# A change to a kernel

A Trainium2 kernel in Tile for eight cores. Each change is traced through the code before it is run; then its result is given, and at the end why.

## The inputs

From the reference program:

~~~python
D_MODEL = 1024
BATCH = 1
SEQ = 1024
DEPTH = 1
HEAD_DIM = 64
A_HEADS = 8
A_WIDTH = A_HEADS * HEAD_DIM
B_HEADS = 8
B_WIDTH = B_HEADS * HEAD_DIM
B_KV = 2
B_HPG = B_HEADS // B_KV
KV_W = B_KV * HEAD_DIM
N_GATES = B_HEADS * 3
CHUNK = 128
L_CMP = 32
STRIDE_CMP = 16
CMP_HIDDEN = 256
L_SEL = 64
N_SEL = 16
WIN = 512
Q_BLOCK = 128
ROPE_THETA = 10000.0
N_GROUPS = 4
EXPERTS_PER_GROUP = 4
N_EXPERTS = N_GROUPS * EXPERTS_PER_GROUP
TOP_K_IN_GROUP = 2
D_FF_EXPERT = 512
D_PLE = 256
EPS = 1e-6
NEG = -1e30
FORCE = 1e6
OFF_Q = 2 * A_WIDTH
OFF_KV = OFF_Q + B_WIDTH
OFF_GATE = OFF_KV + 6 * KV_W
D_IN = OFF_GATE + N_GATES
kernel_name = 'hymba_gmlp_nsa_hiermoe_ple'
~~~

The reference program's inputs, by name, type and shape, before any split over the cores:

~~~text
x: bfloat16 [1, 1024, 1024]
p: bfloat16 [1, 1, 1024, 256]
norm_mix: bfloat16 [1, 1024]
w_in: bfloat16 [1, 1024, 2328]
gmlp_v_norm: bfloat16 [1, 512]
gmlp_w_s: bfloat16 [1, 8, 128, 128]
gmlp_b_s: bfloat16 [1, 8, 128]
cmp_pe_k: bfloat16 [1, 32, 64]
cmp_w1_k: bfloat16 [1, 2048, 256]
cmp_w2_k: bfloat16 [1, 256, 64]
cmp_pe_v: bfloat16 [1, 32, 64]
cmp_w1_v: bfloat16 [1, 2048, 256]
cmp_w2_v: bfloat16 [1, 256, 64]
out_norm_a: bfloat16 [1, 512]
out_norm_b: bfloat16 [1, 512]
w_o: bfloat16 [1, 1024, 1024]
norm_moe: bfloat16 [1, 1024]
router_group: bfloat16 [1, 1024, 4]
router_expert: bfloat16 [1, 1024, 16]
moe_w_gate: bfloat16 [1, 16, 1024, 512]
moe_w_up: bfloat16 [1, 16, 1024, 512]
moe_w_down: bfloat16 [1, 16, 512, 1024]
norm_ple: bfloat16 [1, 1024]
w_ple_proj: bfloat16 [1, 256, 1024]
w_ple_gate: bfloat16 [1, 1024, 1024]
norm_final: bfloat16 [1024]
~~~

## The kernel

This version passes the check below. Lines that stand in the diff are not repeated here, as marked.

~~~python
import numpy as np
import ml_dtypes
import concourse.bass as bass
from concourse import mybir
F32 = mybir.dt.float32
F16 = mybir.dt.float16
BF = mybir.dt.bfloat16
ACT = mybir.ActivationFunctionType
ALU = mybir.AluOpType
AX = mybir.AxisListType
# ... lines 11 to 16 stand in the diff
        "p": (None, None, c8, None),
        "gmlp_v_norm": (None, c8),
        "gmlp_w_s": (None, c8, None, None),
        "gmlp_b_s": (None, c8, None),
        "moe_w_gate": (None, None, None, c8),
        "moe_w_up": (None, None, None, c8),
        "moe_w_down": (None, None, c8, None),
    }
def _consts():
    P = 128
    ident = np.eye(P, dtype=np.float32)
    f16 = {}
    f16["ident"] = ident
    A = np.zeros((P, 64), np.float32)
    B = np.zeros((P, 64), np.float32)
    for m in range(64):
        A[m, m] = 1.0
        if m < 32:
            B[m + 32, m] = -1.0
        else:
            B[m - 32, m] = 1.0
    A2 = np.roll(A, 64, axis=0)
    B2 = np.roll(B, 64, axis=0)
    f16["qA"], f16["qB"] = A * 0.125, B * 0.125
    f16["kcA"], f16["kcB"] = np.concatenate([A2, A2], 1), np.concatenate([B2, B2], 1)
    f16["ksA"], f16["ksB"] = A, B
# ... lines 43 to 49 stand in the diff
    k = np.arange(P)[None, :]
    bf["maskC"] = np.where(k <= q, 0.0, NEGV)
    bf["maskW"] = np.where(k > q, 0.0, NEGV)
    t = np.arange(1024)
    end = np.arange(63) * 16 + 31
    mc = np.where(end[None, :] <= t[:, None], 0.0, NEGV)
    mcp = np.full((1024, 64), NEGV)
    mcp[:, :63] = mc
    bf["maskP"] = mcp.reshape(8, P, 64).transpose(1, 0, 2).reshape(P, 512)
    mt = np.zeros((P, 1024))
# ... lines 60 to 85 stand in the diff
        sb = es.enter_context(tc.sbuf_pool(name="sb", bufs=1))
        wk = es.enter_context(tc.sbuf_pool(name="wk", bufs=2))
        ps = es.enter_context(tc.psum_pool(name="ps", bufs=1))
        def psA(dt=F32, shape=(128, 1024)):
            return ps.tile(list(shape), dt, tag="A", name="psA", bufs=2)
        def psB(dt=F32, shape=(128, 512)):
            return ps.tile(list(shape), dt, tag="B", name="psB", bufs=4)
        mh = sb.tile([128, 128], F32, name="mh")
        nc.gpsimd.memset(mh[:], -0.5)
        def rstd(dst, src):
            nc.vector.tensor_scalar_add(dst, src, EPS)
            nc.gpsimd.tensor_tensor(dst, dst, mh[:, 0:dst.shape[1]], ALU.pow)
        x_sb = sb.tile([128, 8, 1024], BF, name="x_sb", tag="s0")
        w_in = ins["w_in"][0].rearrange("(k p) c -> p k c", p=128)
        wFr = sb.tile([128, 8, 384], BF, name="wFr", tag="a")
        wTr = sb.tile([128, 8, 195], BF, name="wTr", tag="c")
# ... lines 102 to 108 stand in the diff
        def kb(n, rows=128):
            o, w = obf[n]
            return KB[0:rows, o:o + w]
# ... lines 112 to 117 stand in the diff
        wslice(wFr[:, :, 0:64], pid * 64 + 1024, 64)
        wslice(wFr[:, :, 64:128], kvo + 1536, 64)
        wslice(wFr[:, :, 128:192], kvo + 1536 + 2 * 128, 64)
        wslice(wFr[:, :, 192:256], kvo + 1536 + 4 * 128, 64)
        wslice(wFr[:, :, 256:320], pid * 64, 64)
        wslice(wFr[:, :, 320:384], kvo + 1536 + 128, 64)
        wslice(wTr[:, :, 0:64], pid * 64 + 512, 64)
        wslice(wTr[:, :, 64:128], kvo + 1536 + 3 * 128, 64)
        wslice(wTr[:, :, 128:192], kvo + 1536 + 5 * 128, 64)
        wslice(wTr[:, :, 192:195], pid * 3 + 2304, 3)
# ... lines 128 to 134 stand in the diff
        nc.sync.dma_start(out=bsr[:], in_=ins["gmlp_b_s"][0])
        gvb = sb.tile([128, 64], BF, name="gvb")
        nc.sync.dma_start(out=gvb[:], in_=ins["gmlp_v_norm"][0:1, :].to_broadcast([128, 64]))
        w1t = sb.tile([128, 2, 16, 256], BF, name="w1t", tag="s3")
        w1 = {"k": w1t[:, 0], "v": w1t[:, 1]}
        w2 = {}
        peT = {}
        for kv in "kv":
            t = sb.tile([16, 128], BF, name="pe" + kv)
            nc.sync.dma_start(out=t[:], in_=ins["cmp_pe_" + kv][0].rearrange("(l two) d -> l (two d)", two=2))
            peT[kv] = t
            nc.sync.dma_start(out=w1[kv], in_=ins["cmp_w1_" + kv][0].rearrange("(l p) h -> p l h", p=128))
            w2[kv] = sb.tile([128, 2, 64], BF, name="w2" + kv)
            nc.sync.dma_start(out=w2[kv][:], in_=ins["cmp_w2_" + kv][0].rearrange("(a p) d -> p a d", p=128))
        xown = sb.tile([128, 1024], BF, name="xown")
        nc.sync.dma_start(out=xown[:], in_=ins["x"][0, bass.ds(pid * 128, 128), :])
        wor = sb.tile([128, 8, 1024], BF, name="wor", tag="s2")
        nc.sync.dma_start(out=wor[0:64], in_=ins["w_o"][0, 0:512, :].rearrange("(h d) c -> d h c", d=64))
        nc.sync.dma_start(out=wor[64:128], in_=ins["w_o"][0, 512:1024, :].rearrange("(h d) c -> d h c", d=64))
        gcat = sb.tile([128, 8], BF, name="gcat")
        with nc.allow_non_contiguous_dma("gain layout"):
            nc.sync.dma_start(out=gcat[0:64], in_=ins["out_norm_a"][0].rearrange("(h d) -> d h", d=64))
            nc.sync.dma_start(out=gcat[64:128], in_=ins["out_norm_b"][0].rearrange("(h d) -> d h", d=64))
        gmoe = sb.tile([128, 8], BF, name="gmoe")
        nc.sync.dma_start(out=gmoe[:], in_=ins["norm_moe"][0].rearrange("(p k) -> p k", k=8))
        gple = sb.tile([128, 8], BF, name="gple")
        nc.sync.dma_start(out=gple[:], in_=ins["norm_ple"][0].rearrange("(p k) -> p k", k=8))
        rr = sb.tile([128, 8, 20], BF, name="rr")
        nc.sync.dma_start(out=rr[:, :, 0:4], in_=ins["router_group"][0].rearrange("(p k) e -> p k e", k=8))
        nc.sync.dma_start(out=rr[:, :, 4:20], in_=ins["router_expert"][0].rearrange("(p k) e -> p k e", k=8))
        wF = sb.tile([128, 8, 384], F16, name="wF", tag="b")
        wT = sb.tile([128, 8, 195], F16, name="wT", tag="d")
        gm32 = sb.tile([128, 8], F32, name="gm32")
# ... lines 168 to 174 stand in the diff
        for n in range(8):
# ... lines 176 to 182 stand in the diff
                nc.tensor.transpose(pt[:, k], xn[:, k * 128:(k + 1) * 128], k16("ident"))
            nc.any.tensor_copy(xT[:, :, n * 128:(n + 1) * 128], pt[:])
        qs = sb.tile([64, 1024], F16, name="qs", tag="g")
        kcS = sb.tile([128, 1056], F16, name="kcS", tag="e")
# ... lines 187 to 196 stand in the diff
                nc.tensor.matmul(pz[:], lhsT=wF[:, k, u * 128:(u + 1) * 128],
                                 rhs=xT[:, k, half * 512:(half + 1) * 512], start=(k == 0), stop=(k == 7))
            return pz
        def rot(pz, half):
            sl = slice(half * 512, (half + 1) * 512)
            t1 = wk.tile([128, 512], F16, name="t1")
            t2 = wk.tile([128, 512], F16, name="t2")
            nc.vector.tensor_mul(t1[:], pz[:], cos[:, sl])
            nc.vector.tensor_mul(t2[:], pz[:], sin[:, sl])
            return t1, t2
        def rmm(name, t1, t2):
            A, B = k16(name + "A"), k16(name + "B")
            M = A.shape[1]
            pr = psB()
            nc.tensor.matmul(pr[0:M], lhsT=A, rhs=t1[:], start=True, stop=False)
            nc.tensor.matmul(pr[0:M], lhsT=B, rhs=t2[:], start=False, stop=True)
            return pr
        def shifted(S, half, pr):
            lo = half * 512
            nc.scalar.copy(S[0:64, lo:lo + 512], pr[0:64])
            if half == 0:
                nc.scalar.copy(S[64:128, 0:511], pr[64:128, 1:512])
            else:
                nc.scalar.copy(S[64:128, 511:1023], pr[64:128])
        for half in range(2):
            sl = slice(half * 512, (half + 1) * 512)
            pz = projF(0, half)
            t1, t2 = rot(pz, half)
            pr = rmm("q", t1, t2)
            nc.scalar.copy(qs[:, sl], pr[0:64])
            pr = rmm("kc", t1, t2)
            shifted(kcS, half, pr)
            pz = projF(1, half)
            t1, t2 = rot(pz, half)
            pr = rmm("ks", t1, t2)
            nc.scalar.copy(ks[:, sl], pr[0:64])
            pr = rmm("kw", t1, t2)
            nc.scalar.copy(kw[:, sl], pr[0:64])
            pz = projF(2, half)
            nc.scalar.activation(uT[:, sl], pz[0:64], ACT.Gelu_apprx_tanh)
            lo = half * 512
            nc.vector.tensor_copy(vcS[0:64, sl], pz[64:128])
            if half == 0:
# ... lines 240 to 247 stand in the diff
        for n in range(8):
            pz = psB()
            for k in range(8):
                nc.tensor.matmul(pz[:, 0:195], lhsT=xT[:, k, n * 128:(n + 1) * 128], rhs=wT[:, k],
                                 start=(k == 0), stop=(k == 7))
            nc.scalar.activation(vg[:, n], pz[:, 0:64], ACT.Gelu_apprx_tanh)
            nc.scalar.activation(gates[:, n], pz[:, 192:195], ACT.Tanh, scale=0.5)
            nc.vector.tensor_copy(va[:, n, :, 0:64], pz[:, 64:192].rearrange("p (b d) -> p b d", b=2))
            jv = wk.tile([128, 64], F32, name="jv")
            nc.vector.scalar_tensor_tensor(jv[:], vg[:, n], 1.0 / 512.0, vg[:, n], ALU.mult, ALU.mult,
                                           accum_out=ssv[:, n:n + 1])
        nc.vector.tensor_scalar(gates[:], gates[:], 0.5, 0.5, ALU.mult, ALU.add)
        ssall = sb.tile([128, 8, 8], F32, name="ssall")
        with tc.collective(replica_groups=GROUPS, shared_outs=[ssall[:]], sems=1) as cc:
            (recv,) = cc.sems
            cc.remote_dma_broadcast_einops(ssall[:], ssv[:], remote_sem=recv, repeat="R p f -> S p R f")
            cc.wait_inc(recv, 16, acquire=[ssall[:]])
        wgu = sb.tile([128, 2, 16, 8, 64], BF, name="wgu")
        wd = sb.tile([128, 8, 1024], BF, name="wd")
        for e in range(16):
            nc.sync.dma_start(out=wgu[:, 0, e], in_=ins["moe_w_gate"][0, e].rearrange("(p k) f -> p k f", k=8))
            nc.sync.dma_start(out=wgu[:, 1, e], in_=ins["moe_w_up"][0, e].rearrange("(p k) f -> p k f", k=8))
        for e in range(2):
            nc.sync.dma_start(out=wd[64 * e:64 * e + 64], in_=ins["moe_w_down"][0].rearrange("(pr two) f d -> two f pr d", two=2)[e])
        kc = sb.tile([64, 64], F16, name="kc")
        vc = sb.tile([64, 65], F16, name="vc")
        nc.vector.memset(vc[:, 64:65], 1.0)
        for kv, S in (("k", kcS), ("v", vcS)):
            pp = psB(BF, (128, 16))
            nc.tensor.transpose(pp[:], peT[kv][:], kb("ident", 16)[:, 0:16])
            nc.vector.tensor_copy(S[:, 1024:1056:2], pp[:])
            g = sb.tile([128, 2, 63], F16, name="gc" + kv)
            for hh in range(2):
                ph = psB(F32, (128, 65))
                for l in range(16):
                    nc.tensor.matmul(ph[:], lhsT=w1[kv][:, l, hh * 128:(hh + 1) * 128],
                                     rhs=S[:, 2 * l:2 * l + 1025:16], start=(l == 0), stop=(l == 15))
                bc = wk.tile([128, 1], F32, name="bc")
                nc.vector.tensor_copy(bc[:], ph[:, 64:65])
                nc.scalar.activation(g[:, hh], ph[:, 0:63], ACT.Gelu_apprx_tanh, bias=bc[:])
            po = psB(F32, (64, 64))
            if kv == "k":
                for hh in range(2):
                    nc.tensor.matmul(po[:, 0:63], lhsT=w2[kv][:, hh], rhs=g[:, hh], start=(hh == 0), stop=(hh == 1))
                nc.vector.tensor_copy(kc[:, 0:63], po[:, 0:63])
            else:
# ... lines 294 to 300 stand in the diff
        nc.vector.tensor_mul(wsT[:], pw[:], kb("trilT"))
# ... lines 302 to 308 stand in the diff
            pm = psB(F32, (64, 512))
# ... lines 310 to 316 stand in the diff
            qi = qs[:, i * 128:(i + 1) * 128]
            nm = wk.tile([128, 3], F32, name="nm")
            nm16 = wk.tile([128, 3], F16, name="nm16")
            j0 = max(0, i - 4)
            blocks = {0: list(range(0, i + 1)), 1: list(range(j0, i + 1))}
            for b, K in ((0, ks), (1, kw)):
                js = blocks[b]
                S = psA()
                c = 0
                w = len(js) * 128
                while c < w:
                    cw = min(512, w - c)
                    has_diag = c + cw == w
                    has_far = b == 1 and i >= 4 and c == 0
                    nc.tensor.matmul(S[:, c:c + cw], lhsT=qi, rhs=K[:, js[0] * 128 + c:js[0] * 128 + c + cw],
                                     start=True, stop=not (has_diag or has_far))
                    if has_far:
                        nc.tensor.matmul(S[:, 0:128], lhsT=kb("ident"), rhs=kb("maskW"), start=False,
                                         stop=not has_diag)
                    if has_diag:
                        nc.tensor.matmul(S[:, w - 128:w], lhsT=kb("ident"), rhs=kb("maskC"), start=False, stop=True)
                    c += cw
                nc.vector.tensor_reduce(nm[:, b:b + 1], S[:, 0:w], AX.X, ALU.max, negate=True)
            Sc = psB()
            nc.tensor.matmul(Sc[:, 0:63], lhsT=qi, rhs=kc[:, 0:63], start=True, stop=False)
            nc.tensor.matmul(Sc[:, 0:63], lhsT=kb("ident"), rhs=kb("maskP")[:, i * 64:i * 64 + 63], start=False, stop=True)
            nc.vector.tensor_reduce(nm[:, 2:3], Sc[:, 0:63], AX.X, ALU.max, negate=True)
            nc.vector.tensor_scalar_min(nm16[:], nm[:], 60000.0)
            po = psB(F32, (128, 3, 65))
# ... lines 346 to 352 stand in the diff
                    for a, j in enumerate(part):
                        o = ST[:, a * 128:(a + 1) * 128]
                        masked = j == i or (b == 1 and j == i - 4)
                        nc.tensor.matmul(o, lhsT=K[:, j * 128:(j + 1) * 128], rhs=qi, start=True, stop=False)
                        nc.tensor.matmul(o, lhsT=nb, rhs=k16("ident"), start=False, stop=not masked)
                        if masked:
                            nc.tensor.matmul(o, lhsT=kb("maskC" if j == i else "maskW"), rhs=kb("ident"),
                                             start=False, stop=True)
                    nc.scalar.activation(PT[:, c:c + len(part)], ST[:, 0:len(part) * 128].rearrange("p (a q) -> p a q", q=128), ACT.Exp)
                for a, j in enumerate(js):
                    nc.tensor.matmul(po[:, b], lhsT=PT[:, a], rhs=va[:, j, b], start=(a == 0), stop=(a == len(js) - 1))
            STc = psB()
            nc.tensor.matmul(STc[0:63, 0:128], lhsT=kc[:, 0:63], rhs=qi, start=True, stop=False)
            nc.tensor.matmul(STc[0:63, 0:128], lhsT=nm16[:, 2:3].to_broadcast([128, 63]), rhs=k16("ident"), start=False, stop=False)
            nc.tensor.matmul(STc[0:63, 0:128], lhsT=kb("ident", 63)[:, 0:63], rhs=kb("maskPT", 63)[:, i * 128:(i + 1) * 128], start=False, stop=True)
            PTc = wk.tile([64, 128], F16, name="PTc")
            nc.scalar.activation(PTc[0:63], STc[0:63, 0:128], ACT.Exp)
            nc.tensor.matmul(po[:, 2], lhsT=PTc[0:63], rhs=vc[0:63], start=True, stop=True)
            co = wk.tile([128, 3], F32, name="co")
            nc.vector.tensor_scalar_max(co[:], po[:, :, 64], 1e-30)
            nc.vector.reciprocal(co[:], co[:])
            nc.vector.tensor_mul(co[:, 0:2], co[:, 0:2], gates[:, i, 1:3])
            nc.vector.tensor_mul(co[:, 2:3], co[:, 2:3], gates[:, i, 0:1])
            oa_ = wk.tile([128, 64], F32, name="oa_")
            oq = wk.tile([128, 64], F16, name="oq")
            nc.vector.tensor_scalar_mul(oa_[:], po[:, 0, 0:64], co[:, 0:1])
            nc.vector.scalar_tensor_tensor(oa_[:], po[:, 1, 0:64], co[:, 1:2], oa_[:], ALU.mult, ALU.add)
            nc.vector.scalar_tensor_tensor(oq[:], po[:, 2, 0:64], co[:, 2:3], oa_[:], ALU.mult, ALU.add)
            pt = psB(F16, (128, 128))
            nc.tensor.transpose(pt[64:128], oq[:], k16("ident"))
# ... lines 383 to 395 stand in the diff
                                           rearrange="R p S f -> S p R f")
# ... lines 397 to 419 stand in the diff
            ss = sb.tile([128, 1], F32, name="ss" + nm_)
            rs = sb.tile([128, 1], F32, name="rs" + nm_)
            junk = wk.tile([128, 1024], BF, name="junk")
            nc.scalar.activation(junk[:], src, ACT.Square, scale=1.0 / 32.0, accum_out=ss[:])
            rstd(rs[:], ss[:])
            return rs
        rs1 = norm_rstd(h32[:], "h")
        hn = sb.tile([128, 1024], F32, name="hn", tag="f0")
        nc.vector.tensor_scalar_mul(hn[:], h32[:], rs1[:])
        hnT32 = sb.tile([128, 8, 128], F32, name="hnT32", tag="f1")
        gmo32 = sb.tile([128, 8], F32, name="gmo32")
# ... lines 431 to 445 stand in the diff
        pL = psB(F32, (128, 20))
        for k in range(8):
            nc.tensor.matmul(pL[:], lhsT=hnT32[:, k], rhs=rr32[:, k], start=(k == 0), stop=(k == 7))
        lg = sb.tile([128, 20], F32, name="lg")
        nc.vector.tensor_copy(lg[:], pL[:])
        gm = sb.tile([128, 1], F32, name="gm")
        nc.vector.tensor_reduce(gm[:], lg[:, 0:4], AX.X, ALU.max)
        ngm = sb.tile([128, 1], F32, name="ngm")
        nc.vector.tensor_scalar_mul(ngm[:], gm[:], -1.0)
# ... lines 455 to 462 stand in the diff
        m8 = sb.tile([128, 8], F32, name="m8")
        lmf = lm[:].rearrange("p a b -> p (a b)")
        nc.vector.max(m8[:], lmf)
        nm1 = sb.tile([128, 1], F32, name="nm1")
        nc.vector.tensor_scalar_mul(nm1[:], m8[:, 0:1], -1.0)
        ee = sb.tile([128, 16], F32, name="ee")
        nc.scalar.activation(ee[:], lmf, ACT.Exp, bias=nm1[:])
        cm = sb.tile([128, 16], F32, name="cm")
        s2 = sb.tile([128, 1], F32, name="s2")
# ... lines 472 to 511 stand in the diff
            nc.tensor.transpose(pq[:, a], pown[:, a * 128:(a + 1) * 128], kb("ident"))
        pTt = sb.tile([128, 2, 128], BF, name="pTt")
        nc.vector.tensor_copy(pTt[:], pq[:])
        pp = psA()
        for half in range(2):
            for a in range(2):
                nc.tensor.matmul(pp[:, half * 512:(half + 1) * 512], lhsT=pTt[:, a], rhs=wpp[:, a, half * 512:(half + 1) * 512],
                                 start=(a == 0), stop=(a == 1))
# ... lines 520 to 528 stand in the diff
        rs2 = norm_rstd(h2[:], "p")
        hp = sb.tile([128, 1024], BF, name="hp", tag="c")
        nc.vector.tensor_scalar_mul(hp[:], h2[:], rs2[:])
        pT2 = psB(BF, (128, 8, 128))
        for k in range(8):
            nc.tensor.transpose(pT2[:, k], hp[:, k::8], kb("ident"))
        hpT = sb.tile([128, 8, 128], BF, name="hpT", tag="d")
        gpl32 = sb.tile([128, 8], F32, name="gpl32")
        nc.vector.tensor_copy(gpl32[:], gple[:])
        nc.vector.tensor_mul(hpT[:], pT2[:], gpl32[:, :, None].to_broadcast([128, 8, 128]))
        pg = psA()
        for half in range(2):
            for k in range(8):
                nc.tensor.matmul(pg[:, half * 512:(half + 1) * 512], lhsT=hpT[:, k], rhs=wpg[:, k, half * 512:(half + 1) * 512],
                                 start=(k == 0), stop=(k == 7))
        gt = sb.tile([128, 1024], F32, name="gt", tag="f0")
        nc.scalar.activation(gt[:], pg[:], ACT.Sigmoid)
        nc.vector.tensor_mul(gt[:], gt[:], ppj[:])
        nc.vector.tensor_add(h2[:], h2[:], gt[:])
        rs3 = norm_rstd(h2[:], "f")
        fo = sb.tile([128, 1024], BF, name="fo", tag="h")
        nc.vector.scalar_tensor_tensor(fo[:], h2[:], rs3[:], gfb[:], ALU.mult, ALU.mult)
        fA = sb.tile([128, 8, 1024], BF, name="fA", tag="s0")
        with tc.collective(replica_groups=GROUPS, shared_outs=[fA[:]], sems=1) as cc:
            (recv,) = cc.sems
            cc.remote_dma_broadcast_einops(fA[:], fo[:], remote_sem=recv, repeat="R p f -> S p R f")
            cc.wait_inc(recv, 16, acquire=[fA[:]])
        nc.sync.dma_start(out=outs[0][0].rearrange("(n p) d -> p n d", p=128), in_=fA[:])
~~~

## The check

Each version is built for the chip and then run in the instruction-level simulator with its race detector on. The run must end, and the outputs must be finite and agree with the reference within bounds. A version can fail by a data race, a semaphore race, a deadlock, NaN or inf, wrong values, a read of memory that it has not written, or a refusal by the build. The simulator fills memory that was never written with NaN and refuses most reads of bytes that still belong to an earlier tile. Tile gives a tile its slot at its first write; tiles of one tag take their slots in the order in which the code first writes them, while other ready work may be reordered; a deadlock over slots is found when the kernel is built. The race detector takes semaphore waits and drains, with what follows from them, as order. Queue order serves between TensorE's matmuls and transposes, except in the row-tile case below; on another engine it does not order a compute instruction's write after an earlier compute instruction's read, whatever the distance. It also counts as data races, when nothing orders them, two engines on one PSUM bank and 32-partition quadrant, reads included; two matmuls from different row tiles of one tiling mode into one bank and quadrant; and two Pool instructions in which different Q7 cores both read or both write the same 16 partitions, the cores being counted from each operand's start partition. A wait on an engine's compute instruction covers its earlier compute instructions. Most reads of SBUF or PSUM bytes last written under another tensor's name are refused, padding included.

## Change 1, to the kernel above

~~~diff
--- before.py
+++ after.py
@@ -11,6 +11,7 @@
 GROUPS = [list(range(8))]
 EPS = 1e-6
 NEGV = -1e30
+NT = 11
 def input_shard_spec():
     c8 = ("core_a", "core_b", "hbm")
     return {
@@ -43,7 +44,7 @@
     f16["kwA"], f16["kwB"] = A2, B2
     inv = 1.0 / (10000.0 ** (np.arange(32, dtype=np.float64) / 32.0))
     ang = np.arange(1024, dtype=np.float64)[None, :] * inv[np.arange(P) % 32][:, None]
-    f16["cos"], f16["sin"] = np.cos(ang), np.sin(ang)
+    csn = np.concatenate([np.cos(ang), np.sin(ang)], 1).astype(np.float16)
     bf = {}
     bf["ident"] = ident
     q = np.arange(P)[:, None]
@@ -60,26 +61,38 @@
     mt[:63] = mc.T
     bf["maskPT"] = mt
     bf["trilT"] = (q <= k).astype(np.float32)
-    blk = np.zeros((P, P))
-    blk[:64, :64] = 1.0 / 512
-    blk[64:, 64:] = 1.0 / 512
+    blk = np.zeros((P, 2))
+    blk[:64, 0] = 1.0 / 512
+    blk[64:, 1] = 1.0 / 512
     bf["blk"] = blk
-    bf["ones"] = np.ones((P, 64))
+    bf["ones"] = np.ones((P, P))
+    bf["U"] = (q < k).astype(np.float32)
+    f16["iota"] = np.broadcast_to(np.arange(P), (P, P))
+    f16["iota16"] = np.broadcast_to(np.arange(P) % 16, (P, P))
+    f16["E"] = (q % 16 == k % 16).astype(np.float32)
+    f16["E2"] = (q // 16 == np.arange(8)[None, :]).astype(np.float32)
+    f32 = {}
+    f32["ident"] = ident
+    f32["tok"] = np.arange(8)[None, :] * 128 + q
+    f32["m128"] = np.broadcast_to(np.arange(8) * 128, (P, 8))
+    f32["iota11"] = np.broadcast_to(np.arange(NT), (P, NT))
+    f32["one"] = np.ones((P, 4))
     def pack(d, dt):
         off, cols = {}, 0
         for n, a in d.items():
             off[n] = (cols, a.shape[1])
             cols += a.shape[1]
         return np.ascontiguousarray(np.concatenate(list(d.values()), 1).astype(dt)), off
-    return pack(f16, np.float16), pack(bf, ml_dtypes.bfloat16)
+    return csn, pack(f16, np.float16), pack(bf, ml_dtypes.bfloat16), pack(f32, np.float32)
 def kernel(tc, ins, outs):
     nc = tc.nc
-    (c16, o16), (cbf, obf) = _consts()
+    ccs, (c16, o16), (cbf, obf), (c32, o32) = _consts()
     pid = nc.partition_id()
     kvo = nc.s_assert_within(pid >> 2, 0, 1) * 64
+    dcs = nc.inline_tensor(ccs, name="constcs")
     d16 = nc.inline_tensor(c16, name="const16")
     dbf = nc.inline_tensor(cbf, name="constbf")
-    did = nc.inline_tensor(np.eye(128, dtype=np.float32), name="const32")
+    did = nc.inline_tensor(c32, name="const32")
     import contextlib
     es = contextlib.ExitStack()
     with es:
@@ -102,7 +115,10 @@
         gmix = sb.tile([128, 8], BF, name="gmix")
         K16 = sb.tile([128, c16.shape[1]], F16, name="K16")
         KB = sb.tile([128, cbf.shape[1]], BF, name="KB")
-        id32 = sb.tile([128, 128], F32, name="id32")
+        K32 = sb.tile([128, c32.shape[1]], F32, name="K32")
+        def k32(n):
+            o, w = o32[n]
+            return K32[:, o:o + w]
         def k16(n, rows=128):
             o, w = o16[n]
             return K16[0:rows, o:o + w]
@@ -112,6 +128,8 @@
         xr = ins["x"][0].rearrange("(n p) d -> p n d", p=128)
         nc.sync.dma_start(out=x_sb[:, 0:2], in_=xr[:, 0:2])
         nc.sync.dma_start(out=K16[:], in_=d16[:, :])
+        KCS = sb.tile([128, 2048], F16, name="KCS", tag="tcs")
+        nc.sync.dma_start(out=KCS[:], in_=dcs[:, :])
         nc.sync.dma_start(out=gmix[:], in_=ins["norm_mix"][0].rearrange("(k p) -> p k", p=128))
         def wslice(dst, off, n):
             nc.sync.dma_start(out=dst, in_=w_in[:, :, bass.ds(off, n)])
@@ -128,7 +146,7 @@
         for i in range(1, 4):
             nc.sync.dma_start(out=x_sb[:, 2 * i:2 * i + 2], in_=xr[:, 2 * i:2 * i + 2])
         nc.sync.dma_start(out=KB[:], in_=dbf[:, :])
-        nc.sync.dma_start(out=id32[:], in_=did[:, :])
+        nc.sync.dma_start(out=K32[:], in_=did[:, :])
         wsr = sb.tile([128, 128], BF, name="wsr")
         nc.sync.dma_start(out=wsr[:], in_=ins["gmlp_w_s"][0, 0])
         bsr = sb.tile([1, 128], BF, name="bsr")
@@ -168,7 +186,7 @@
         nc.vector.tensor_copy(gm32[:], gmix[:])
         for k in range(8):
             nc.vector.tensor_scalar_mul(wF[:, k], wFr[:, k], gm32[:, k:k + 1])
-            nc.gpsimd.tensor_scalar_mul(wT[:, k], wTr[:, k], gm32[:, k:k + 1])
+            nc.vector.tensor_scalar_mul(wT[:, k], wTr[:, k], gm32[:, k:k + 1])
         xT = sb.tile([128, 8, 1024], F16, name="xT", tag="s1")
         ssx = sb.tile([128, 8], F32, name="ssx")
         rsx = sb.tile([128, 8], F32, name="rsx")
@@ -176,7 +194,7 @@
             junk = wk.tile([128, 1024], BF, name="junk")
             nc.scalar.activation(junk[:], x_sb[:, n], ACT.Square, scale=1.0 / 32.0, accum_out=ssx[:, n:n + 1])
             rstd(rsx[:, n:n + 1], ssx[:, n:n + 1])
-            xn = wk.tile([128, 1024], F16, name="xn")
+            xn = wk.tile([128, 1024], F16, name="xn", tag="w2k", bufs=3)
             nc.vector.tensor_scalar_mul(xn[:], x_sb[:, n], rsx[:, n:n + 1])
             pt = psB(F16, (128, 8, 128))
             for k in range(8):
@@ -187,10 +205,10 @@
         vcS = sb.tile([128, 1056], F16, name="vcS", tag="f")
         ks = sb.tile([64, 1024], F16, name="ks", tag="h")
         kw = sb.tile([64, 1024], F16, name="kw", tag="i")
-        uT = sb.tile([64, 1024], F16, name="uT")
+        uT = sb.tile([64, 1024], F16, name="uT", tag="j")
         for S in (kcS, vcS):
             nc.vector.memset(S[64:128, 1023:1024], 0.0)
-        cos, sin = k16("cos"), k16("sin")
+        cos, sin = KCS[:, 0:1024], KCS[:, 1024:2048]
         def projF(u, half):
             pz = psB()
             for k in range(8):
@@ -240,8 +258,8 @@
                 nc.vector.tensor_copy(vcS[64:128, 0:511], pz[64:128, 1:512])
             else:
                 nc.vector.tensor_copy(vcS[64:128, 511:1023], pz[64:128])
-        vg = sb.tile([128, 8, 64], F32, name="vg")
-        va = sb.tile([128, 8, 2, 65], F16, name="va")
+        vg = sb.tile([128, 8, 64], F32, name="vg", tag="l")
+        va = sb.tile([128, 8, 2, 65], F16, name="va", tag="n")
         gates = sb.tile([128, 8, 3], F32, name="gates")
         ssv = sb.tile([128, 8], F32, name="ssv")
         nc.vector.memset(va[:, :, :, 64:65], 1.0)
@@ -294,7 +312,7 @@
                 for hh in range(2):
                     nc.tensor.matmul(po[0:63], lhsT=g[:, hh], rhs=w2[kv][:, hh], start=(hh == 0), stop=(hh == 1))
                 nc.vector.tensor_copy(vc[0:63, 0:64], po[0:63])
-        catT = sb.tile([128, 1024], F16, name="catT")
+        catT = sb.tile([128, 1024], F16, name="catT", tag="k")
         pw = psB(BF, (128, 128))
         nc.tensor.transpose(pw[:], wsr[:], kb("ident"))
         wsT = sb.tile([128, 128], BF, name="wsT")
@@ -302,7 +320,7 @@
         rsv = sb.tile([128, 8], F32, name="rsv")
         nc.vector.reduce_sum(rsv[:], ssall[:].rearrange("p r n -> p n r"), axis=AX.X)
         rstd(rsv[:], rsv[:])
-        vn = sb.tile([128, 8, 64], F16, name="vn")
+        vn = sb.tile([128, 8, 64], F16, name="vn", tag="m")
         for n in range(8):
             nc.vector.scalar_tensor_tensor(vn[:, n], vg[:, n], rsv[:, n:n + 1], gvb[:], ALU.mult, ALU.mult)
         for half in range(2):
@@ -310,7 +328,7 @@
             for j in range(4):
                 n = half * 4 + j
                 nc.tensor.matmul(pm[:, j * 128:(j + 1) * 128], lhsT=vn[:, n], rhs=wsT[:], start=True, stop=False)
-                nc.tensor.matmul(pm[:, j * 128:(j + 1) * 128], lhsT=kb("ones", 1), rhs=bsr[:], start=False, stop=True)
+                nc.tensor.matmul(pm[:, j * 128:(j + 1) * 128], lhsT=kb("ones", 1)[:, 0:64], rhs=bsr[:], start=False, stop=True)
             sl = slice(half * 512, (half + 1) * 512)
             nc.vector.tensor_mul(catT[0:64, sl], pm[:], uT[:, sl])
         for i in range(8):
@@ -346,7 +364,7 @@
             for b, K in ((0, ks), (1, kw)):
                 js = blocks[b]
                 nb = nm16[:, b:b + 1].to_broadcast([128, 128])
-                PT = wk.tile([128, 8, 128], F16, name="PT")
+                PT = wk.tile([128, 8, 128], F16, name="PT", tag="w2k", bufs=3)
                 for c in range(0, len(js), 4):
                     part = js[c:c + 4]
                     ST = psB()
@@ -383,13 +401,13 @@
             nc.scalar.copy(catT[64:128, i * 128:(i + 1) * 128], pt[64:128])
         wpg = sb.tile([128, 8, 1024], BF, name="wpg", tag="s3")
         nc.sync.dma_start(out=wpg[:], in_=ins["w_ple_gate"][0].rearrange("(p k) c -> p k c", k=8))
-        wpp = sb.tile([128, 2, 1024], BF, name="wpp")
+        wpp = sb.tile([128, 2, 1024], BF, name="wpp", tag="tcs")
         nc.sync.dma_start(out=wpp[:], in_=ins["w_ple_proj"][0].rearrange("(a p) c -> p a c", p=128))
         pown = sb.tile([128, 256], BF, name="pown")
         nc.sync.dma_start(out=pown[:], in_=ins["p"][0, 0])
         gfb = sb.tile([128, 1024], BF, name="gfb", tag="i")
         nc.sync.dma_start(out=gfb[:], in_=ins["norm_final"][None, :].to_broadcast([128, 1024]))
-        rc = sb.tile([128, 8, 128], F16, name="rc")
+        rc = sb.tile([128, 8, 128], F16, name="rc", tag="m")
         with tc.collective(replica_groups=GROUPS, shared_outs=[rc[:]], sems=1) as cc:
             (recv,) = cc.sems
             cc.remote_dma_broadcast_einops(rc[:], catT[:].rearrange("p (s t) -> p s t", s=8), remote_sem=recv,
@@ -397,23 +415,25 @@
             cc.wait_inc(recv, 16, acquire=[rc[:]])
         gc32 = sb.tile([128, 8], F32, name="gc32")
         nc.vector.tensor_copy(gc32[:], gcat[:])
-        wo = sb.tile([128, 8, 1024], F16, name="wo", tag="s1")
-        for h in range(8):
-            nc.gpsimd.tensor_scalar_mul(wo[:, h], wor[:, h], gc32[:, h:h + 1])
         sq = sb.tile([128, 8, 128], BF, name="sq", tag="e")
         nc.vector.tensor_mul(sq[:], rc[:], rc[:])
-        pss = psB(F32, (128, 128))
+        pss = psB(F32, (128, 2))
         for h in range(8):
-            nc.tensor.matmul(pss[:], lhsT=kb("blk"), rhs=sq[:, h], start=(h == 0), stop=(h == 7))
-        rsc = sb.tile([128, 128], F32, name="rsc")
-        rstd(rsc[:], pss[:])
+            nc.tensor.matmul(pss[:], lhsT=sq[:, h], rhs=kb("blk"), start=(h == 0), stop=(h == 7))
+        rc2 = sb.tile([128, 2], F32, name="rc2")
+        rstd(rc2[:], pss[:])
+        rc16 = sb.tile([128, 2, 64], F16, name="rc16")
+        nc.vector.tensor_copy(rc16[:], rc2[:, :, None].to_broadcast([128, 2, 64]))
+        prb = psB(F32, (128, 128))
+        nc.tensor.matmul(prb[:], lhsT=rc16[:].rearrange("p a b -> p (a b)"), rhs=k16("ident"), start=True, stop=True)
         catn = sb.tile([128, 8, 128], F16, name="catn", tag="f")
-        nc.vector.tensor_mul(catn[:], rc[:], rsc[:, None, :].to_broadcast([128, 8, 128]))
+        for h in range(8):
+            nc.vector.scalar_tensor_tensor(catn[:, h], rc[:, h], gc32[:, h:h + 1], prb[:], ALU.mult, ALU.mult)
         pH = psA()
         for half in range(2):
             for h in range(8):
                 nc.tensor.matmul(pH[:, half * 512:(half + 1) * 512], lhsT=catn[:, h],
-                                 rhs=wo[:, h, half * 512:(half + 1) * 512], start=(h == 0), stop=(h == 7))
+                                 rhs=wor[:, h, half * 512:(half + 1) * 512], start=(h == 0), stop=(h == 7))
         h32 = sb.tile([128, 1024], F32, name="h32", tag="b")
         nc.vector.tensor_add(h32[:], pH[:], xown[:])
         def norm_rstd(src, nm_):
@@ -431,15 +451,15 @@
         nc.vector.tensor_copy(gmo32[:], gmoe[:])
         pT = psA(F32, (128, 8, 128))
         for k in range(8):
-            nc.tensor.transpose(pT[:, k], hn[:, k::8], id32[:])
+            nc.tensor.transpose(pT[:, k], hn[:, k::8], k32("ident"))
         nc.vector.tensor_mul(hnT32[:], pT[:], gmo32[:, :, None].to_broadcast([128, 8, 128]))
-        hnTb = sb.tile([128, 8, 128], BF, name="hnTb", tag="g")
-        nc.vector.tensor_copy(hnTb[:], hnT32[:])
-        hnA = sb.tile([128, 8, 8, 128], BF, name="hnA", tag="s0")
+        hnTb = sb.tile([128, 128, 8], BF, name="hnTb", tag="g")
+        nc.vector.tensor_copy(hnTb[:].rearrange("p t k -> p k t"), hnT32[:])
+        hnA = sb.tile([128, 1024, 8], BF, name="hnA", tag="s0")
         with tc.collective(replica_groups=GROUPS, shared_outs=[hnA[:]], sems=1) as cc:
             (recv,) = cc.sems
-            cc.remote_dma_broadcast_einops(hnA[:].rearrange("p r k t -> p r (k t)"), hnTb[:].rearrange("p k t -> p (k t)"), remote_sem=recv,
-                                           repeat="R p f -> S p R f")
+            cc.remote_dma_broadcast_einops(hnA[:].rearrange("p (r t) k -> p r (t k)", r=8), hnTb[:].rearrange("p t k -> p (t k)"),
+                                           remote_sem=recv, repeat="R p f -> S p R f")
             cc.wait_inc(recv, 16, acquire=[hnA[:]])
         rr32 = sb.tile([128, 8, 20], F32, name="rr32")
         nc.vector.tensor_copy(rr32[:], rr[:])
@@ -455,8 +475,14 @@
         eg = sb.tile([128, 4], F32, name="eg")
         sg_ = sb.tile([128, 1], F32, name="sg_")
         nc.scalar.activation(eg[:], lg[:, 0:4], ACT.Exp, bias=ngm[:], accum_out=sg_[:])
+        rt = sb.tile([128, 8], F32, name="rt")
+        ge = sb.tile([128, 4], F32, name="ge")
+        nc.vector.tensor_scalar(ge[:], lg[:, 0:4], gm[:], None, ALU.is_ge)
+        gs = sb.tile([128, 4], F32, name="gs")
+        nc.vector.tensor_tensor_scan(gs[:], k32("one"), ge[:], 0.0, ALU.mult, ALU.add)
+        nc.vector.scalar_tensor_tensor(rt[:, 0:4], gs[:], 1.5, ge[:], ALU.is_lt, ALU.mult)
         pen = sb.tile([128, 4], F32, name="pen")
-        nc.vector.tensor_scalar(pen[:], lg[:, 0:4], gm[:], -1e30, ALU.is_lt, ALU.mult)
+        nc.vector.tensor_scalar(pen[:], rt[:, 0:4], 1.0, 1e30, ALU.subtract, ALU.mult)
         lm = sb.tile([128, 4, 4], F32, name="lm")
         nc.vector.tensor_tensor(lm[:], lg[:, 4:20].rearrange("p (a b) -> p a b", a=4),
                                 pen[:, :, None].to_broadcast([128, 4, 4]), ALU.add)
@@ -472,40 +498,118 @@
         nc.vector.scalar_tensor_tensor(cm[:], lmf, m8[:, 1:2], ee[:], ALU.is_ge, ALU.mult, accum_out=s2[:])
         nc.vector.tensor_mul(s2[:], s2[:], sg_[:])
         nc.vector.reciprocal(s2[:], s2[:])
-        nc.vector.tensor_scalar_mul(cm[:], cm[:], s2[:])
-        cmA = sb.tile([128, 8, 16], F32, name="cmA")
-        with tc.collective(replica_groups=GROUPS, shared_outs=[cmA[:]], sems=1) as cc:
+        c4 = sb.tile([128, 4], F32, name="c4")
+        nc.vector.reduce_sum(c4[:], cm[:].rearrange("p (a b) -> p b a", a=4), axis=AX.X)
+        nc.vector.tensor_scalar_mul(rt[:, 4:8], c4[:], s2[:])
+        rtA = sb.tile([128, 8, 8], F32, name="rtA")
+        with tc.collective(replica_groups=GROUPS, shared_outs=[rtA[:]], sems=1) as cc:
             (recv,) = cc.sems
-            cc.remote_dma_broadcast_einops(cmA[:], cm[:], remote_sem=recv, repeat="R p f -> S p R f")
-            cc.wait_inc(recv, 16, acquire=[cmA[:]])
-        yA = sb.tile([128, 8, 1024], BF, name="yA", tag="s1")
+            cc.remote_dma_broadcast_einops(rtA[:], rt[:], remote_sem=recv, repeat="R p f -> S p R f")
+            cc.wait_inc(recv, 16, acquire=[rtA[:]])
+        I32 = mybir.dt.int32
+        U16 = mybir.dt.uint16
+        M9 = sb.tile([128, 9, 4], BF, name="M9")
+        nc.vector.memset(M9[:, 8], 0.0)
+        nc.vector.tensor_copy(M9[:, 0:8], rtA[:, :, 0:4])
+        pR = psB(F32, (128, 9, 4))
+        nc.tensor.matmul(pR[:], lhsT=kb("U"), rhs=M9[:], start=True, stop=False)
         for r in range(8):
-            py = psA()
-            for g in range(4):
-                p1 = psB(F32, (128, 2, 4, 64))
-                for k in range(8):
-                    nc.tensor.matmul(p1[:], lhsT=hnA[:, r, k], rhs=wgu[:, :, 4 * g:4 * g + 4, k, :], start=(k == 0), stop=(k == 7))
-                sg = wk.tile([128, 4, 64], F32, name="sg")
-                nc.scalar.activation(sg[:], p1[:, 0], ACT.Silu)
-                nc.vector.tensor_mul(sg[:], sg[:], cmA[:, r, 4 * g:4 * g + 4, None].to_broadcast([128, 4, 64]))
-                hd = wk.tile([128, 4, 64], BF, name="hd")
-                nc.vector.tensor_mul(hd[:], p1[:, 1], sg[:])
-                pt = psB(BF, (128, 2, 128))
-                hdf = hd[:].rearrange("p a b -> p (a b)")
+            nc.tensor.matmul(pR[:, r + 1:9], lhsT=kb("ones"), rhs=M9[:, r:r + 1].to_broadcast([128, 8 - r, 4]),
+                             start=False, stop=(r == 7))
+        cmp = sb.tile([128, 4, 8], F32, name="cmp")
+        nc.vector.tensor_tensor(cmp[:], pR[:, 8, :, None].to_broadcast([128, 4, 8]),
+                                k32("m128")[:, None, :].to_broadcast([128, 4, 8]), ALU.is_gt)
+        nt = sb.tile([128, 4], F32, name="nt")
+        nc.vector.reduce_sum(nt[:], cmp[:], axis=AX.X)
+        cs = sb.tile([128, 4], F32, name="cs")
+        nc.vector.tensor_tensor_scan(cs[:], k32("one"), nt[:], 0.0, ALU.mult, ALU.add)
+        gcmp = sb.tile([128, NT, 3], F32, name="gcmp")
+        nc.vector.tensor_tensor(gcmp[:], k32("iota11")[:, :, None].to_broadcast([128, NT, 3]),
+                                cs[:, None, 0:3].to_broadcast([128, NT, 3]), ALU.is_ge)
+        gj = sb.tile([128, NT], F32, name="gj")
+        nc.vector.reduce_sum(gj[:], gcmp[:], axis=AX.X)
+        gji = sb.tile([128, NT], I32, name="gji")
+        nc.vector.tensor_copy(gji[:], gj[:])
+        base = sb.tile([128, 4], F32, name="base")
+        nc.vector.tensor_sub(base[:], cs[:], nt[:])
+        sl4 = sb.tile([128, 8, 4], F32, name="sl4")
+        nc.vector.scalar_tensor_tensor(sl4[:], base[:, None, :].to_broadcast([128, 8, 4]), 128.0, pR[:, 0:8], ALU.mult, ALU.add)
+        nc.vector.tensor_mul(sl4[:], sl4[:], rtA[:, :, 0:4])
+        slot = sb.tile([128, 8], F32, name="slot")
+        nc.vector.reduce_sum(slot[:], sl4[:], axis=AX.X)
+        si = sb.tile([128, 8], I32, name="si")
+        nc.vector.tensor_copy(si[:], slot[:])
+        sp = sb.tile([128, 4, 8], I32, name="sp")
+        nc.vector.tensor_single_scalar(sp[:, 0], si[:], 15, ALU.bitwise_and)
+        nc.vector.tensor_single_scalar(sp[:, 1], si[:], 4, ALU.arith_shift_right)
+        nc.vector.tensor_single_scalar(sp[:, 2], si[:], 127, ALU.bitwise_and)
+        nc.vector.tensor_single_scalar(sp[:, 3], si[:], 7, ALU.arith_shift_right)
+        sf = sb.tile([128, 4, 8], F32, name="sf")
+        nc.vector.tensor_copy(sf[:], sp[:])
+        Aw = sb.tile([128, 8, 128], F16, name="Aw", tag="j")
+        Cw = sb.tile([128, 8, 88], F16, name="Cw", tag="l")
+        Ap = sb.tile([128, 8, 128], F16, name="Ap", tag="k")
+        pI = psB(F32, (128, 88))
+        for r in range(8):
+            nc.vector.tensor_scalar(Aw[:, r], k16("iota16"), sf[:, 0, r:r + 1], None, ALU.is_equal)
+            nc.vector.tensor_scalar(Cw[:, r], k16("iota")[:, 0:88], sf[:, 1, r:r + 1], k32("tok")[:, r:r + 1], ALU.is_equal, ALU.mult)
+            nc.tensor.matmul(pI[:], lhsT=Aw[:, r], rhs=Cw[:, r], start=(r == 0), stop=(r == 7))
+        idx = sb.tile([128, 88], U16, name="idx")
+        nc.vector.tensor_scalar_mul(idx[:], pI[:], 4.0)
+        J = sb.tile([128, 8, NT], F16, name="J", tag="n")
+        nc.vector.tensor_tensor(J[:], k32("iota11")[:, None, :].to_broadcast([128, 8, NT]),
+                                sf[:, 3, :, None].to_broadcast([128, 8, NT]), ALU.is_equal)
+        Cp = sb.tile([128, 8, NT, 4], F16, name="Cp")
+        nc.vector.tensor_tensor(Cp[:], J[:, :, :, None].to_broadcast([128, 8, NT, 4]),
+                                rtA[:, :, None, 4:8].to_broadcast([128, 8, NT, 4]), ALU.mult)
+        pC = psB(F32, (128, NT, 4))
+        for r in range(8):
+            nc.vector.tensor_scalar(Ap[:, r], k16("iota"), sf[:, 2, r:r + 1], None, ALU.is_equal)
+            nc.tensor.matmul(pC[:], lhsT=Ap[:, r], rhs=Cp[:, r], start=(r == 0), stop=(r == 7))
+        cS = sb.tile([128, NT, 4], F32, name="cS")
+        nc.vector.tensor_copy(cS[:], pC[:])
+        S8 = sb.tile([128, 8, 8], F16, name="S8")
+        nc.vector.tensor_tensor(S8[:], k16("E2")[:, None, :].to_broadcast([128, 8, 8]), slot[:, :, None].to_broadcast([128, 8, 8]), ALU.mult)
+        pU = psB(F32, (128, 64))
+        nc.tensor.matmul(pU[:], lhsT=k16("E"), rhs=S8[:], start=True, stop=True)
+        idxU = sb.tile([128, 64], U16, name="idxU")
+        nc.vector.tensor_scalar_mul(idxU[:], pU[:], 4.0)
+        yT = sb.tile([128, NT * 128, 8], BF, name="yT", tag="s1")
+        hnV = hnA[:].rearrange("p t k -> p (t k)").bitcast(F32).rearrange("p (t k) -> p t k", k=4)
+        for j in range(NT):
+            gr = nc.tensor.value_load(gji[0:1, j:j + 1], min_val=0, max_val=3)
+            xg = wk.tile([128, 128, 8], BF, name="xg", tag="w2k", bufs=3)
+            nc.gpsimd.indirect_copy(xg[:].rearrange("p t k -> p (t k)").bitcast(F32).rearrange("p (t k) -> p t k", k=4), hnV,
+                                    idx[:, 8 * j:8 * j + 8], True)
+            p1 = psB(F32, (128, 2, 4, 64))
+            for k in range(8):
+                nc.tensor.matmul(p1[:], lhsT=xg[:, :, k], rhs=wgu[:, :, bass.ds(gr * 4, 4), k, :], start=(k == 0), stop=(k == 7))
+            sg = wk.tile([128, 4, 64], F32, name="sg")
+            nc.scalar.activation(sg[:], p1[:, 0], ACT.Silu)
+            nc.vector.tensor_mul(sg[:], sg[:], cS[:, j, :, None].to_broadcast([128, 4, 64]))
+            hd = wk.tile([128, 4, 64], BF, name="hd")
+            nc.vector.tensor_mul(hd[:], p1[:, 1], sg[:])
+            pt = psB(BF, (128, 2, 128))
+            hdf = hd[:].rearrange("p a b -> p (a b)")
+            for a in range(2):
+                nc.tensor.transpose(pt[:, a], hdf[:, a * 128:(a + 1) * 128], kb("ident"))
+            hT = wk.tile([128, 2, 128], BF, name="hT")
+            nc.any.tensor_copy(hT[:], pt[:])
+            py = psA(F32, (128, 8, 128))
+            for kk in range(8):
                 for a in range(2):
-                    nc.tensor.transpose(pt[:, a], hdf[:, a * 128:(a + 1) * 128], kb("ident"))
-                hT = wk.tile([128, 2, 128], BF, name="hT")
-                nc.any.tensor_copy(hT[:], pt[:])
-                for a in range(2):
-                    for half in range(2):
-                        nc.tensor.matmul(py[:, half * 512:(half + 1) * 512], lhsT=hT[:, a],
-                                         rhs=wd[:, 2 * g + a, half * 512:(half + 1) * 512],
-                                         start=(g == 0 and a == 0), stop=(g == 3 and a == 1))
-            nc.any.tensor_copy(yA[:, r], py[:])
-        yr = sb.tile([128, 8, 1024], BF, name="yr", tag="s2")
+                    nc.tensor.matmul(py[:, kk], lhsT=wd[:, bass.ds(gr * 2 + a, 1), kk * 128:(kk + 1) * 128].rearrange("p a b -> p (a b)"), rhs=hT[:, a],
+                                     start=(a == 0), stop=(a == 1))
+            nc.any.tensor_copy(yT[:, j * 128:(j + 1) * 128].rearrange("p t k -> p k t"), py[:])
+        yA = sb.tile([128, 8, 128, 8], BF, name="yA", tag="s0")
+        yV = yT[:].rearrange("p t k -> p (t k)").bitcast(F32).rearrange("p (t k) -> p t k", k=4)
+        for r in range(8):
+            nc.gpsimd.indirect_copy(yA[:, r].rearrange("p t k -> p (t k)").bitcast(F32).rearrange("p (t k) -> p t k", k=4), yV,
+                                    idxU[:, 8 * r:8 * r + 8], True)
+        yr = sb.tile([128, 8, 128, 8], BF, name="yr", tag="s2")
         with tc.collective(replica_groups=GROUPS, shared_outs=[yr[:]], sems=1) as cc:
             (recv,) = cc.sems
-            cc.remote_dma_broadcast_einops(yr[:], yA[:], remote_sem=recv, rearrange="R p S f -> S p R f")
+            cc.remote_dma_broadcast_einops(yr[:].rearrange("p r t k -> p r (t k)"), yA[:].rearrange("p r t k -> p r (t k)"), remote_sem=recv, rearrange="R p S f -> S p R f")
             cc.wait_inc(recv, 16, acquire=[yr[:]])
         pq = psB(BF, (128, 2, 128))
         for a in range(2):
@@ -520,9 +624,9 @@
         ppj = sb.tile([128, 1024], F32, name="ppj", tag="a")
         nc.any.tensor_copy(ppj[:], pp[:])
         py = psA()
-        for half in range(2):
+        for kk in range(8):
             for r in range(8):
-                nc.tensor.matmul(py[:, half * 512:(half + 1) * 512], lhsT=kb("ident"), rhs=yr[:, r, half * 512:(half + 1) * 512],
+                nc.tensor.matmul(py[:, kk * 128:(kk + 1) * 128], lhsT=yr[:, r, :, kk], rhs=kb("ident"),
                                  start=(r == 0), stop=(r == 7))
         h2 = sb.tile([128, 1024], F32, name="h2", tag="f1")
         nc.vector.tensor_add(h2[:], py[:], h32[:])
~~~

### Trace

1. Hunks in order.
- `NT = 11`. Constants: cos/sin move to `csn`; `blk` shrinks to 2 columns, `ones` widens to 128; new `U`, `iota`, `iota16`, `E`, `E2` and an f32 pack.
- `KCS` (tag tcs, later `wpp`), `K32` for `id32`; the `wT` scaling moves to VectorE.
- Tags: `xn`/`PT`/`xg` on w2k with 3 buffers; uT/Aw j, vg/Cw l, va/J n, catT/Ap k, vn/rc m.
- `wo` goes: the gain joins `catn`, the norm goes through `rc2`, `rc16`, `prb`.
- `hnTb`, `hnA` become token-major.
- The router sends `rt` (mask and 4 weights). Then ranks, slots, 11 gathered tiles, a gather back, and a transposing final sum.

2. Does SBUF still hold everything? Per partition, rounded to 32 bytes:
- s0, s2, s3 49152; s1 is now yT, 1408*8*2 = 22528; wgu and wd 49152. Sum 120832.
- a, b 12288; c, d 6272; e, f 4224; g, h, i 6144; j, k, l, m 8192; n 2080; f0, f1 8192. Sum 168224.
- tcs 4096; K16 2336 (1160 columns), KB 4640 (2306), K32 640; xown 2048. Sum 181984.
- Setup tiles (mh, wsr, bsr, gvb, pe, w2, gains, rr) 2720; gates through rsv 1472; pown, gc32, rc2, rc16, norms, gmo32, rr32 1696; router 672; routing tiles 2656; pTt, gpl32 544. Sum 191744.
- wk: junk 4096, w2k 6144, t1/t2 4096, jv 512, small attention tiles 1536, sg 2048, hd 1024, hT 1024 = 20480.
The total is 212224. The Trainium skill on SBUF gives about 208 KiB usable, 212992 bytes. It fits by some hundred bytes, thin but positive.

3. PSUM: psA is 2 x 2 banks and psB 4 x 1, so 8. New psB tiles are at most one bank (p1 is 512 fp32); py as `(128, 8, 128)` fp32 is 4096 bytes, and each kk slice lies inside one bank.

4. Could a shared tag be overwritten early or deadlock? First writes run in code order. KCS is last read in `rot`, long before wpp. vn is read by the `pm` matmuls, rc arrives after catT is complete. catT's last reader is the rc send, and Ap follows the later rtA receive. x_sb, hnA, yA, fA share s0: yA's first gather waits for hnA's eleventh read, and no xg read depends on yA. wor is now read until `pH`; yr comes after the expert phase. Three w2k buffers serve xn, PT and xg, each read by consumers that need no later w2k tile. No cycle appears.

5. `pss` is now [token, 2]: `lhsT=sq[:, h]`, `rhs=kb("blk")`, giving the mean for each half of the partitions. `rstd` uses `mh[:, 0:2]`. `prb = rc16.T @ ident` gives prb[m, t], m = 64a+b. `catn = rc * gc32 * prb` has one PSUM input. wor in bf16 meets catn in fp16; the `pm` matmul already pairs fp16 vn with bf16 wsT. Algebraically the same.

6. Are ranks right? `U` is q < k, so the first matmul gives exclusive prefixes in each rank block. For r = 0, `pR[:, 1:9]` gains block 0's total, 8 columns; r = 3 has 5; r = 7 only `pR[:, 8:9]`. Shapes match `8 - r`. The first matmul has `start=True` over all 36 columns, and M9[:, 8] is zeroed, so later ones accumulate on set bits. pR[:, 8] holds the totals.

7. `nt` counts m in 0..896 below the total, that is ceil(n/128); `cs` is its cumulative sum. The worst sum is 11, equal to NT. Sample counts 300, 200, 400, 124 give nt 3, 2, 4, 1 and cs 3, 5, 9, 10; gj for j = 0 is 0, for 4 is 1, for 10 is 3. That stays in value_load's 0..3. The slot is base*128 + rank, at most 1407, exact in fp32.

8. Mask: `ge` marks maxima, the scan counts them, `gs < 1.5` keeps the first; `pen` is 0 or -1e30. Other groups' ee is 0, so `c4` folds the chosen group's four weights, scaled by 1/(s2*sg_).

9. Index tables. `pI[p, c]` sums token ids with slot&15 = p%16 and slot>>4 = c. Slot 37 lands at p%16 = 5, column 2. Ids to 1023 are exact in fp16. Empty slots give 0, hence token 0 with weight 0 in `cS`: finite, and never gathered back. `idx` takes 8 columns per tile, 128 entries. `pU` via `E` and `S8` puts the slot of token 16c + m%16 of rank r at column 8r+c; 1407 is exact in fp16.

10. Operands: both pointer scalars in the `Cw` line are fp32, so they share one dtype, as the Trainium skill on VectorE requires. The `Cp` operand needs strides 8, 0, 1 over 8, 11, 4: three free dims. Is that too many? The skill names three 3-D patterns for this layout, and the SBUF page takes partitions from a separate dim, so it is legal. All starts are at partition 0, and no VectorE instruction has two PSUM inputs.

11. Gather: `indirect_copy` works on SBUF only, so the PSUM ban on GpSimd is kept. hnV has 4096 fp32 words, yV 5632; the offsets times 4 reach 4092 and 5628, with inner runs of 4, ending at the last word. The Trainium skill does not say how this instruction counts indices; word offsets agree with the multiplication and are in bounds. All operands start at partition 0 and each core owns its 16 partitions, so consecutive Pool instructions do not mix cores. yT is fully written for j = 0..10 before yA.

12. Expert tile: gr picks experts 4gr..4gr+3 by `bass.ds(gr * 4, 4)`, giving rhs [128, 2, 4, 64] as p1. `xg[:, :, k]` pairs with features 8p+k, matching hn[:, k::8]. hT's chunk a holds experts 4gr+2a and +1, and wd block `gr * 2 + a` is that pair. py[:, kk] is [output column, slot]; the a = 0 start of kk = 1 clears the bank's bits, but kk = 0 is finished and its data stays. The copy puts column kk*128+p into yT[p, t, kk].

13. The return: yA[:, r] is [p, t, k] for the tokens of rank r; the collective swaps ranks. The final matmul's `lhsT=yr[:, r, :, kk]`, `rhs=kb("ident")` gives [token, column], summed over eight ranks into columns kk*128 onward. The groups run one after another per kk, and h2 reads afterwards.

14. Register use: value_load on TensorE reads gji[0:1, j], written in full by VectorE beforehand; Tile orders that across engines. The size-1 dynamic dim of wd collapses with the 128-column dim.

15. Weighing: no certain fault appeared. The riskiest access is the `indirect_copy` from yV with idxU, closed by `NT * 128` tokens in yT and a slot bound of 1407. What remains is the thin space margin and the builder's treatment of gathers and register-held slices. The forecast is that it builds and agrees with the reference.

Verdict before the run: it passes the check (chance of passing: 69 in 100).

### Result

The version passed the check.

## Why change 1 passed

A near version deadlocked:

~~~text
concourse.bass_interp.DeadlockException: Deadlock detected!
Tile cs_1481 (needed by I-1482, InstTensorScalarPtr from kernel.py::525) is waiting for a slot of tag 'cs' (without tag= or offset=, a tile's tag is its name) of pool 'sb' (bufs=1); all of that tag's slots are held by wpp_1328.
If the tiles on a line above must be live at the same time, raise bufs= for their tag or give some of them another tag.
Core 0, ins I-1484, InstTensorTensor from kernel.py::527 deadlocked waiting for instruction I-1482, InstTensorScalarPtr from kernel.py::525 to complete in instruction I-1484
[cut]
~~~

From that version to this one:

~~~diff
--- before.py
+++ after.py
@@ -129,5 +129,5 @@
         nc.sync.dma_start(out=x_sb[:, 0:2], in_=xr[:, 0:2])
         nc.sync.dma_start(out=K16[:], in_=d16[:, :])
-        KCS = sb.tile([128, 2048], F16, name="KCS", tag="cs")
+        KCS = sb.tile([128, 2048], F16, name="KCS", tag="tcs")
         nc.sync.dma_start(out=KCS[:], in_=dcs[:, :])
         nc.sync.dma_start(out=gmix[:], in_=ins["norm_mix"][0].rearrange("(k p) -> p k", p=128))
@@ -402,5 +402,5 @@
         wpg = sb.tile([128, 8, 1024], BF, name="wpg", tag="s3")
         nc.sync.dma_start(out=wpg[:], in_=ins["w_ple_gate"][0].rearrange("(p k) c -> p k c", k=8))
-        wpp = sb.tile([128, 2, 1024], BF, name="wpp", tag="cs")
+        wpp = sb.tile([128, 2, 1024], BF, name="wpp", tag="tcs")
         nc.sync.dma_start(out=wpp[:], in_=ins["w_ple_proj"][0].rearrange("(a p) c -> p a c", p=128))
         pown = sb.tile([128, 256], BF, name="pown")
~~~

The place that could most easily have broken is a tag name. The `cs` tile of the group table has no `tag=`, so the message's rule, printed with it, gives it the tag `cs`. In the near version `KCS` and `wpp` carried `tag="cs"` too, in pool `sb` with `bufs=1`.

There `wpp` held the only slot, as the message says. Its readers are the `pp` matmuls. `pp = psA()` comes after the expert loop's `py` tiles in tag A, and tiles of one tag are first written in code order. Those `py` tiles need `gr`, read from `gji`, which comes from `gj`, `gcmp` and so `cs`. The scan I-1482 therefore waited for a slot whose release depended on it; I-1484, likely the `gcmp` comparison, waited for I-1482. The message names the holder and the waiter; the rest of the ring is read from the code.

Here `tag="tcs"` keeps `KCS` and `wpp` to themselves: `KCS` is last read in `rot`, and no other tile is named `tcs`.

One name clash remains: `name="s2"` shares tag `s2` with `wor` and `yr`. It is sequential: `wor` ends at `pH`, `s2` at the `rt[:, 4:8]` product, and `yr` follows. Tile found the near version's deadlock while building, so no program existed.

The trace in hindsight. The forecast was right, but step 4, which had to decide it, closed the tags without treating untagged names as tags. It never tested `cs`, and its s2 sequence "yr comes after the expert phase" leaves out the tile named `s2` between `wor` and `yr`.

Step 2 is false at "router 672": `s2` lies in tag `s2`, so 640. The total is 212192, not 212224, and the margin 32 bytes wider than step 2 had it.

The other recounts hold: 11 tiles at most, slot 1407, 1160, 2306 and 159 constant columns. Step 11 rested on a guess about how `indirect_copy` counts; the result settles that in the simulator, as it does the register-held slices and the space. On the chip: not run.

To carry over. When a change adds a pool tag or an untagged tile, compare every explicit tag with every tile name in that pool. For each match, check that the holder's last reader does not depend on the later tile.
